# A change to a kernel

A Trainium2 kernel in raw Bass. Each change is traced through the code before it is run; then its result is given, and at the end why.

## The inputs

From the reference program:

~~~python
D_MODEL = 1024
BATCH = 1
SEQ = 1024
DEPTH = 2
DEC_BATCH = 8
DEC_SEQ = 1
PAST_LEN = 1024
PAGE_SIZE = 128
N_A_LAYERS = DEPTH // 2
N_B_LAYERS = DEPTH - N_A_LAYERS
D_RNN = D_MODEL
LRU_HEADS = 8
LRU_BLOCK = D_RNN // LRU_HEADS
LRU_CONV_W = 4
LRU_C = 8.0
N_HEADS = 16
HEAD_DIM = 64
N_KV_HEADS = 4
GROUP = N_HEADS // N_KV_HEADS
Q_WIDTH = N_HEADS * HEAD_DIM
L_CMP = 32
D_CMP = 16
CMP_HIDDEN = 128
L_SEL = 64
TOP_N = 8
WINDOW = 512
Q_BLOCK = 128
ROT_DIM = HEAD_DIM // 4
ROPE_THETA = 500000.0
N_KV_SLOTS = 4
D_FF = 3 * D_MODEL
FFN_CONV_W = 3
N_MOD = 6
EPS = 1e-6
NEG_INF = -1e30
FORCED_SCORE = 1e6
kernel_name = 'hawk_nsa_yoco_decode_step'
~~~

The reference program's inputs, by name, type and shape:

~~~text
x_prompt: float32 [1, 1024, 1024]
x_sample: float32 [8, 1, 1024]
c_prompt: float32 [1, 1024]
c_sample: float32 [8, 1024]
cache_nsa_kv: float32 [80, 128, 4, 4, 64]
page_table: int32 [8, 8]
state_nsa_win: float32 [8, 512, 2, 4, 64]
state_lru_h: float32 [1, 8, 1024]
state_lru_conv: float32 [1, 8, 3, 1024]
state_ffn_conv: float32 [2, 8, 2, 6144]
w_mod: float32 [2, 1024, 6144]
b_mod: float32 [2, 6144]
g_norm: float32 [2, 4, 1024]
w_lru_in: float32 [1, 1024, 2048]
b_lru_in: float32 [1, 2048]
w_lru_conv: float32 [1, 4, 1024]
b_lru_conv: float32 [1, 1024]
w_lru_gate: float32 [1, 2, 8, 128, 128]
b_lru_gate: float32 [1, 2, 1024]
lru_lambda: float32 [1, 1024]
w_lru_out: float32 [1, 1024, 1024]
g_kv: float32 [1024]
w_mod_kv: float32 [1024, 2048]
b_mod_kv: float32 [2048]
w_kv: float32 [1024, 1536]
pe_cmp: float32 [2, 32, 64]
w_cmp1: float32 [2, 2048, 128]
b_cmp1: float32 [2, 128]
w_cmp2: float32 [2, 128, 64]
w_nsa_qg: float32 [1, 1024, 1072]
w_nsa_out: float32 [1, 1024, 1024]
w_ffn_in: float32 [2, 1024, 6144]
w_ffn_conv: float32 [2, 3, 6144]
b_ffn_conv: float32 [2, 6144]
w_ffn_out: float32 [2, 3072, 1024]
~~~

## The kernel

This version passes the check below. Parts that the changes do not touch are left out, as marked.

~~~python
import numpy as np
import concourse.bass as bass
from concourse import mybir
F32 = mybir.dt.float32
F32R = mybir.dt.float32r
I32 = mybir.dt.int32
ALU = mybir.AluOpType
ACT = mybir.ActivationFunctionType
AXX = mybir.AxisListType.X
ds = bass.ds
P = 128
D = 1024
KT = D // P
NPR = 1024
NS = 8
TOK = NPR + NS
# ... lines 17 to 23 left out
PAIRS = 4
CHUNKS = FT // PAIRS
LRU_W = 4
EPS = 1e-6
QT = NPR // P
# ... lines 29 to 32 left out
PAGES = 8
# ... lines 34 to 44 left out
PLACE = {slot: n for n, slot in enumerate(SLOTS)}
# ... lines 46 to 57 left out
def rolled(eng, first, last, body):
    body(first)
    if last - first == 2:
        body(first + 1)
    elif last - first > 2:
        with eng.Fori(first + 1, last) as i:
            body(i)
def build(nc, a, o):
# ... lines 66 to 90 left out
    ts = sb("ts", [P, KT, NS])
# ... lines 92 to 107 left out
    def view(name, region, shape, dt=F32, at_byte=0):
        assert at_byte + 4 * int(np.prod(shape[1:])) <= REG * 5
        return sb(name, shape, dt, offset=reg[region] + at_byte)
    def pack(names, region):
        out, off = {}, 0
        for n, shape, dt in names:
            out[n] = view(n, region, shape, dt, off)
# ... lines 115 to 117 left out
    X = view("X", 4, [P, KT, TOK])
    HA = [view("hA_hi", 1, [P, KT, TOK], F32R), view("hA_lo", 2, [P, KT, TOK], F32R)]
    SS = [view("s_hi", 0, [P, KT, TOK], F32R), view("s_lo", 3, [P, KT, TOK], F32R)]
    HB = [view("hB_hi", 2, [P, KT, WIDE], F32R), view("hB_lo", 3, [P, KT, WIDE], F32R)]
    OS = [view("o_lo", 2, [P, KT, TOK], F32R), view("o_hi", 3, [P, KT, TOK], F32R)]
    XQ = view("xq", 4, [P, KT * TOK + 16])
    QR = XQ[:, 0:KT * TOK].rearrange("p (k t) -> p k t", t=TOK)
    Y = view("gelu_y", 3, [P, KT, TOK])
    O1 = view("O1", 1, [P, KT, TOK])
    O0 = view("O0", 0, [P, KT, TOK])
    G = [view("g_hi", 1, [P, PAIRS, TOK], F32R), view("g_lo", 1, [P, PAIRS, TOK], F32R, REG // 2)]
    mw = [view(f"mw{i}", 1 + i // 2, [P, 4, 1024], F32, i % 2 * 16384) for i in range(4)]
    mrow = view("mrow", 3, [P, 4, 512])
    cT = view("cT", 3, [P, KT * NC], F32, 8192)
    def norm_bufs(region):
        return pack([(f"{n}_{region}", [P, TOK], F32) for n in ("sq0", "sq1", "t0", "t1", "h0", "h1")], region)
    NB = {r: norm_bufs(r) for r in (0, 1, 2)}
    WX = [(view(f"wx_hi{r}", r, [P, 1024], F32R, 16640), view(f"wx_lo{r}", r, [P, 1024], F32R, 20736)) for r in range(2)]
    F = pack([("ua", [P, WIDE + 2], F32), ("ub", [P, WIDE + 2], F32), ("wsum", [P, 48], F32), ("bq", [P, 2], F32), ("za", [P, TOK], F32), ("zb", [P, TOK], F32),
              ("gel", [P, TOK], F32), ("g32", [P, TOK], F32), ("fst", [P, 48, 2, NS], F32),
              ("fsc", [P, 48, NS], F32), ("utail", [P, 48, 10], F32)], 4)
    L = pack([("lu", [P, TOK + 3], F32), ("uc", [P, TOK], F32), ("hs", [P, TOK], F32), ("tr", [P, TOK], F32),
              ("ti", [P, TOK], F32), ("lq", [P, TOK], F32), ("am", [P, TOK], F32), ("gw", [P, 256], F32),
              ("lst", [P, KT, 3, NS], F32), ("lh0", [P, KT, NS], F32), ("lsc", [P, KT, NS], F32),
              ("ltail", [P, KT, 11], F32), ("hlast", [P, KT, NC], F32)], 4)
    def kvbuf(name, shape, dt, off):
        return view(name, 0, shape, dt, off)
    K2 = [kvbuf("k2_k", [P, 8, 4, 64], F32, 0), kvbuf("k2_v", [P, 8, 4, 64], F32, 8192)]
    KH = [kvbuf("k_sel", [P, 2, NPR], F32, 16384), kvbuf("k_win", [P, 2, NPR], F32, 24576)]
    VT = [kvbuf("v_sel", [P, QT, 256], F32, 49152), kvbuf("v_win", [P, QT, 256], F32, 57344)]
    kb = [kvbuf(f"kb{i}", [P, WIDE], F32, 33024 + 4192 * i) for i in range(2)]
    kx = kvbuf("kx", [P, WIDE], F32, 33024 + 2 * 4192)
    perm = kvbuf("perm", [P, P], F32, 65536)
    aw = [wbase]
    def awbuf(name, shape, dt=F32):
        ap = sb(name, shape, dt, offset=aw[0])
        aw[0] += (4 * int(np.prod(shape[1:])) + 31) // 32 * 32
        assert aw[0] <= wbase + 24576
        return ap
    selm = awbuf("selm", [P, 4, QT, 16])
    gtok = awbuf("gtok", [P, QT, 48])
    gsmp = awbuf("gsmp", [NS, 48])
    wmask = awbuf("wmask", [P, 640])
    pt = [awbuf(f"pt{i}", [P, 2, 512]) for i in range(2)]
    mt2 = [view("mt2_even", 3, [P, 2, NPR]), view("mt2_odd", 3, [P, 2, NPR], F32, 8192)]
    qpk, qsw = kvbuf("qpk", [P, TOK], F32, 33024), kvbuf("qsw", [P, TOK], F32, 33024 + 4192)
# ... lines 164 to 169 stand in the diff
    C = pack([("w1k", [P, 16, P], F32), ("w1v", [P, 16, P], F32), ("w2", [P, 2, 64], F32), ("pe", [P, 64], F32),
              ("hid", [P, 2, 4, 64], F32), ("kc", [P, 2, 2, 64], F32), ("vc", [P, 2, P], F32),
              ("cadd", [P, QT, 64], F32), ("cmul", [P, QT, 64], F32), ("m1", [P, QT, 16], F32), ("m2", [P, QT, 16], F32),
              ("im0", [P, 2, 64], F32), ("im", [P, 2, 2, 4, 16], F32), ("top", [P, 8, 8], F32), ("im2", [P, 2, 4, 16], F32), ("imt", [P, 2, 2, 64], F32),
              ("cm", [P, 8], F32), ("cs", [P, 8], F32), ("ct", [P, 4, P], F32)], 3)
    C["b1c"] = misc[:, 6:8]
    OC = view("oc", 2, [P, KT, TOK])
    vall = view("vall", 0, [P, NS, PAGES, 256])
    sbuf_s = [view(f"pages{i}", 3 + i, [P, PAGES, 768]) for i in range(2)]
    skw = [view(f"kwin{i}", 3 + i, [P, 2, 512], F32, 24576) for i in range(2)]
    vwin = view("vwin", 3, [P, NS, 4, 256])
    pT = view("pT", 4, [P, 13, P])
    pnT = view("pnT", 4, [NS, 2, P], F32, 13 * 512)
    s_s = view("s_s", 4, [P, 1025], F32, 28672)
    wo_raw = view("wo_raw", 4, [P, 1024], F32, 8192)
    WO = (view("wo_hi", 4, [P, 1024], F32R, 12288), view("wo_lo", 4, [P, 1024], F32R, 16384))
    spot = [at[0]]
    at[0] = wbase + 24576
    def run_of(start, limit, items):
        off = start
        out = []
        for n, shape, dt in items:
            out.append(sb(n, shape, dt, offset=off))
            off += (4 * int(np.prod(shape[1:])) + 31) // 32 * 32
        assert off <= limit, (off, limit)
        return out
    (sw1k, sw2, sE, kcs, s_c, s_hm, s_smp, sg48, sgate, snm, ssum, sim_, stop_, sim2, ssel, pnew, ptab) = run_of(
        spots["rms"], spots["rms"] + 3 * 4128,
        [("sw1k", [P, 16, P], F32), ("sw2", [P, 2, 64], F32), ("sE", [NS, P], F32), ("kcs", [P, 2, 63], F32), ("s_c", [P, 64], F32),
         ("s_hm", [P, 16], F32), ("s_smp", [P, NS], F32), ("sg48", [P, 3, 16], F32), ("sgate", [P, 3], F32), ("snm", [P, 3], F32),
         ("ssum", [P, 3], F32), ("sim_", [P, 17], F32), ("stop_", [P, 8], F32), ("sim2", [P, 17], F32), ("ssel", [P, 17], F32),
         ("pnew", [P, 2, NS], F32), ("ptab", [1, NS * PAGES], I32)])
    aw0 = wbase
    vcs, qp0, qp1 = run_of(aw0 + 3776, aw0 + 16384, [("vcs", [P, NS, 256], F32), ("qpad0", [P, NS, 2, 32], F32),
                                                     ("qpad1", [P, NS, 2, 32], F32)])
    sw1v = sb("sw1v", [P, 16, P], offset=aw0 + 16384)
    qpad = [qp0, qp1]
    shid = sb("shid", [P, 2, 4, 64], offset=aw0)
    s_w = sb("s_w", [P, 513], offset=aw0 + 3776 + 2 * 8192)
    PA = nc.alloc_psum_tensor("PA", [P, NCH, 512], F32).ap()
    PB = nc.alloc_psum_tensor("PB", [P, NCH, 512], F32).ap()
    both = nc.alloc_psum_tensor("PCD", [P, 2, 512], F32).ap()
    PC, PD = both[:, 0, :], both[:, 1, :]
    PS = [PA, PB]
    S = {}
    def sem(n):
        if n not in S:
            S[n] = nc.alloc_semaphore(n)
        return S[n]
# ... lines 219 to 254 left out
    def add_bias(dve, d0, n, src, folded):
        t = d0 + FIRST
        dst = modT[:, t:t + n, :] if isinstance(d0, int) else modT[:, ds(t, n), :]
        bias = vec[:, t:t + n] if isinstance(d0, int) else vec[:, ds(t, n)]
        dve.wait_ge(sem("md_fold"), folded)
        dve.tensor_tensor(dst, src.rearrange("p (q c) -> p q c", c=NC), bias.unsqueeze(2).broadcast_to([P, n, NC]),
# ... lines 261 to 267 left out
    def mod_load(sp, p, tiles=mt):
        after(sp, sem("md_rows"), p)
        t = p * 2 + FIRST
        src = a["mw"][t:t + 2] if isinstance(p, int) else a["mw"][ds(t, 2)]
        sp.dma_start(tiles, src.rearrange("t p n -> p t n")).then_inc(sem("mt_in"), 16)
# ... lines 273 to 295 left out
    def square(act, n, k, src):
# ... lines 297 to 299 left out
        act.activation(c3(out) if src.ndim == 3 else out, src, ACT.Square).then_inc(sem("nsq_ready"), 1)
# ... lines 301 to 334 left out
    def ffn_act(act, l):
        E0, D0, t0 = FFN_EV[l], FFN_DONE[l], (T_FFN0, T_FFN1)[l]
        act.wait_ge(sem("x_spill"), (64, 192)[l])
        def pair(c, p, mod):
            n = c * PAIRS + (p + FT * l)
            for b, u in enumerate(("ua", "ub")):
# ... lines 341 to 365 left out
    def ffn_dve(dve, l):
# ... lines 367 to 386 left out
        def conv(c, p, n, f):
            for b, (u, z) in enumerate(((F["ua"], F["za"]), (F["ub"], F["zb"]))):
# ... lines 389 to 391 left out
                last = isinstance(c, int) and c == CHUNKS - 1 and p == PAIRS - 1 and b == 1
                if last:
# ... lines 394 to 418 left out
                if not last:
# ... lines 420 to 445 left out
        def sums_out(c, first):
            for n in range(KT):
                dve.wait_ge(sem("tile_done"), c * 16 + (D0 + 10 + n + 1 if not (first == "last") else D0 + 8 + n + 1))
                ps = PS[(D0 + n) % 2][:, :, 0:CH]
                dst = c3(O0[:, n, :])
                dve.tensor_tensor(dst, dst, ps, ALU.add).then_inc(sem("sum_out"), 1)
                if first == "last" and n >= 2:
                    acc_add(dve, (3, 7)[l], n - 1)
            if first == "last":
# ... lines 455 to 479 left out
        sums_out(CHUNKS - 1, "last")
        dve.drain()
    def ffn_pe(pe, tile, norm_tiles, l):
        t0 = (T_FFN0, T_FFN1)[l]
        E0, V0, D0 = FFN_EV[l], 48 * l, FFN_DONE[l]
        def products(ws, ps, acts, k, w0, first, last):
            whi, wlo = w_hi[ws], w_lo[ws]
            for n, (w, x) in enumerate(((whi, acts[0]), (whi, acts[1]), (wlo, acts[0]))):
                for c in range(NCH):
                    mm = pe.matmul(PS[ps][:, c, 0:CH], w[:, w0:w0 + P], x[:, k, c * CH:(c + 1) * CH],
                                   start=(first and n == 0), stop=(last and n == 2))
# ... lines 491 to 624 left out
    def kv_dve(dve):
# ... lines 626 to 637 left out
        def used(n):
            kind, t = n // 2, n % 2
            if kind < 2:
                for half in range(2):
                    for par in range(2):
                        src = kb[n % 2][half * 64:half * 64 + 64, 0:NPR].rearrange("p (n m two) -> p m n two", m=8, two=2)
                        cp = dve.tensor_copy(K2[kind][par * 64:par * 64 + 64, :, 2 * t + half, :], src[:, :, :, par])
                cp.then_inc(sem("kb_used"), 1)
# ... lines 646 to 677 left out
        dve.tensor_tensor(ts, X[:, :, NPR:TOK], msamp(7), ALU.mult)
# ... lines 679 to 690 left out
    def edge_hi(dve, shift):
        dve.tensor_copy(HB[0][:, :, NPR:TOK], ts)
# ... lines 693 to 695 left out
    def edge_lo(dve, shift):
        dve.tensor_tensor(HB[1][:, :, NPR:TOK], ts, HB[0][:, :, NPR:TOK].bitcast(F32), ALU.subtract)
# ... lines 698 to 716 left out
    def q_hi(act, first, last):
        for k in range(first, last):
# ... lines 719 to 744 left out
    def gates_pe(pe):
        pe.wait_ge(sem("gate_tanh"), 1)
        for i in range(QT):
# ... lines 748 to 763 left out
    def q_dve(dve):
# ... lines 765 to 775 left out
        dve.tensor_copy(ts, QR[:, :, NPR:TOK]).then_inc(sem("ts_kept"), 1)
# ... lines 777 to 781 left out
        dve.tensor_scalar(flat(gtok), PC[:, 0:QT * 48], 0.5, 0.5, ALU.mult, ALU.add)
        dve.tensor_scalar(gsmp, PD[0:NS, 0:48], 0.5, 0.5, ALU.mult, ALU.add).then_inc(sem("gates_ready"), 1)
        dve.drain()
    def compress_pe(pe, kv, first, last):
        out = PB[:, kv, 0:260].rearrange("p (g c) -> p g c", c=65)
        for m in range(first, last):
# ... lines 788 to 797 left out
    def stage_c_pe(pe):
# ... lines 799 to 824 left out
        def scores(u):
            t, i = u // QT, u % QT
            if u >= 2:
                pe.wait_ge(sem("sc_read"), u - 1)
            for r in range(4):
                mm = pe.matmul(blocks(PA[:, u % 2, r * P:(r + 1) * P], i), QR[:, t * 4 + r, i * P:(i + 1) * P],
# ... lines 831 to 842 left out
        for u in range(16):
            t = u // QT
# ... lines 845 to 867 left out
    def stage_c_act(act):
# ... lines 869 to 877 left out
        def exps(u):
            sc = blocks(pbuf[u % 2][:, 0:512], u % QT)
# ... lines 880 to 882 left out
        for u in range(16):
            t, i = u // QT, u % QT
# ... lines 885 to 926 left out
    def stage_c_dve(dve):
        dve.wait_ge(sem("cmp_mm"), 4)
        for half in range(2):
            hs = slice(64 * half, 64 * half + 64)
            cp = dve.tensor_copy(C["kc"][hs, :, half, 0:63], PA[hs, 0, 0:126].rearrange("p (t n) -> p t n", n=63))
        cp.then_inc(sem("cmp_ready"), 1)
# ... lines 933 to 936 left out
        def masked(u):
            i = u % QT
# ... lines 939 to 942 left out
        def highest(u):
            dve.tensor_reduce(C["cm"], blocks(PA[:, u % 2, :], u % QT), AXX, ALU.max)
        def lowered(u):
            i = u % QT
# ... lines 947 to 959 left out
        for u in range(16):
            t, i = u // QT, u % QT
# ... lines 962 to 985 left out
            if u == 0:
                dve.wait_ge(sem("cmp_mm"), 6)
                for half in range(2):
                    vs = slice(64 * half, 64 * half + 63)
                    cp = dve.tensor_copy(C["vc"][vs, :, 64 * half:64 * half + 64],
                                         PB[vs, 2, 0:128].rearrange("p (t n) -> p t n", n=64))
                cp.then_inc(sem("cmp_ready"), 1)
# ... lines 993 to 1011 left out
            if u % 4 < 2 and u >= 4:
                drop_four(dve, (u - 4) // QT, (u - 4) % QT // 4 * 4, u % 4)
# ... lines 1014 to 1024 left out
        elif step == 1:
            dve.tensor_tensor(qsw, qsw, sinT, ALU.mult)
        else:
            dve.tensor_tensor(qpk, qpk, qsw, ALU.add).then_inc(sem("q_turned"), 1)
        dve.drain()
    def pack_out(sp, t):
        sp.wait_ge(sem("q_scaled"), 4 * (t + 1))
        four = slice(4 * t, 4 * t + 4)
        for h in range(2):
            sp.dma_start(q_dram[0].rearrange("(n h d) c -> h d n c", h=2, d=16)[h][:, four],
                         QR[64 * h:64 * h + 16, four]).then_inc(sem("qpk_out"), 16)
            for half in range(2):
                to = q_dram[1].rearrange("(n h a d) c -> h a d n c", h=2, a=2, d=8)[h][1 - half][:, four]
                sp.dma_start(to, QR[64 * h + 8 * half:64 * h + 8 * half + 8, four]).then_inc(sem("qpk_out"), 16)
    def tables_in(sp):
        sp.wait_ge(sem("kb_rotated"), 4)
        for dst, src in ((cosT, a["cos_packed"]), (sinT, a["sin_packed"])):
            sp.dma_start(dst, src).then_inc(sem("qpk_in"), 16)
    def pack_in(sp, t):
        if t == 0:
            sp.wait_ge(sem("kb_used"), 12)
            sp.wait_ge(sem("kb_out0"), 16 * 6)
            sp.wait_ge(sem("kb_out1"), 16 * 6)
        else:
            sp.wait_ge(sem("qpk_turned0"), 16)
        sp.wait_ge(sem("qpk_out"), 16 * 6 * (t + 1))
        for i, dst in enumerate((qpk, qsw)):
            sp.dma_start(dst, q_dram[i][t * P:(t + 1) * P]).then_inc(sem("qpk_in"), 16)
    def turned_out(act, t):
        act.wait_ge(sem("q_turned"), t + 1)
        act.dma_start(q_dram[2][t * P:(t + 1) * P], qpk).then_inc(sem(f"qpk_turned{t}"), 16)
    def turned_back(act, t):
        act.wait_ge(sem(f"qpk_turned{t}"), 16)
        act.wait_ge(sem("sc_done"), 8 * (t + 1))
        act.wait_ge(sem("ts_kept"), 1)
# ... lines 1060 to 1066 stand in the diff
    GROUPS, LAST_GROUP, FIRST_GROUP, UNIT_END, SLOT, EVICTED = [], [], [], [], [], []
    _pos, _owner = 0, [None] * RING
    for _j, (_r, _t, _i) in enumerate(BLOCKS):
        _tiles = []
        for _b in range(2):
            _kt = branch_tiles(_i, _b)
            if _pos + len(_kt) > RING:
                _pos = 0
            SLOT.append(_pos)
            _tiles += [(_b, _k, _pos + _n) for _n, _k in enumerate(_kt)]
            _pos += len(_kt)
            UNIT_END.append(None)
        FIRST_GROUP.append(len(GROUPS))
        for _p in range(0, len(_tiles), 4):
            _g = _tiles[_p:_p + 4]
            EVICTED.append(max([_owner[_x] + 1 for _, _, _x in _g if _owner[_x] is not None], default=0))
            for _b, _k, _x in _g:
                _owner[_x] = len(GROUPS)
                UNIT_END[2 * _j + _b] = len(GROUPS)
            GROUPS.append((_j, _g))
        LAST_GROUP.append(len(GROUPS) - 1)
    NG = len(GROUPS)
    NU = 2 * len(BLOCKS)
    def runs(g, split_diagonal):
        j, tiles = GROUPS[g]
        i = BLOCKS[j][2]
        out = []
        for n, (b, k, x) in enumerate(tiles):
            if out and out[-1][0] == b and not (split_diagonal and b == 0 and k == i):
                out[-1][4] += 1
            else:
                out.append([b, k, x, n, 1])
        return out
    def att_pe(pe):
        pe.wait_ge(sem("sc_read"), 16)
        pe.wait_ge(sem("ct_ready"), 16)
        pe.wait_ge(sem("oc_done"), 16)
        pe.wait_ge(sem("md_add"), 18)
# ... lines 1105 to 1111 stand in the diff
                for half in range(2):
                    hs = slice(64 * half, 64 * half + 64)
                    mm = pe.matmul(PS[half][:, g % 2, n * P:(n + w) * P], QR[hs, r + 4 * t, i * P:(i + 1) * P],
                                   KH[b][hs, t, k * P:(k + w) * P], start=True, stop=True, skip_group_check=True)
            mm.then_inc(sem("s_done"), 1)
        def transposes(g):
            j, tiles = GROUPS[g]
            pe.wait_ge(sem("p_ready"), 2 * (2 * j + tiles[-1][0]) + 2)
            after(pe, sem("pt_ready"), g)
            for half in range(2):
                for n, (b, k, x) in enumerate(tiles):
                    for e in range(2):
                        q = slice(64 * e, 64 * e + 64)
                        c = (half * len(tiles) + n) * 64
                        mm = pe.transpose(PCD[e][:, c:c + 64], ring[half][q, x * P:(x + 1) * P], ident[q, q])
            mm.then_inc(sem("t_done"), 1)
        def values(g):
            j, tiles = GROUPS[g]
            r, t, i = BLOCKS[j]
            if g == FIRST_GROUP[j]:
                after(pe, sem("oc_added"), j - 1)
            pe.wait_ge(sem("pt_ready"), g + 1)
            for n, (b, k, x) in enumerate(tiles):
                for half in range(2):
                    mm = pe.matmul(PS[j % 2][64 * half:64 * half + 64, 2, 0:P],
                                   VT[b][:, k, t * P + 64 * half:t * P + 64 * half + 64],
                                   flat(pt[g % 2])[:, (half * len(tiles) + n) * P:(half * len(tiles) + n + 1) * P], start=(b == 0 and k == 0),
                                   stop=(b == 1 and k == i), skip_group_check=True)
            mm.then_inc(sem("pv_done"), 1)
        for s in range(NG + LAG + 1):
            if 0 <= s - LAG < NG:
                transposes(s - LAG)
            if s < NG:
                scores(s)
            if 0 <= s - LAG - 1:
# ... lines 1147 to 1151 left out
    def att_act(act):
# ... lines 1153 to 1157 left out
        def exps(u):
            n = len(branch_tiles(BLOCKS[u // 2][2], u % 2)) * P
            for half in range(2):
                act.wait_ge(sem("max_done"), 2 * UNIT_END[u] + half + 1)
                p = ring[half][:, SLOT[u] * P:SLOT[u] * P + n]
                act.activation(p, p, ACT.Exp, bias=nmx[:, u % 16, half:half + 1], scale=-1.0,
                               accum_out=psm[:, u % 16, half:half + 1]).then_inc(sem("exp_done"), 1)
        for s in range(NG + LAG):
            if 0 <= s - LAG:
                copy_out(s - LAG)
            for u in range(NU):
                if UNIT_END[u] == s - 1:
                    exps(u)
        act.drain()
    def att_dve(dve):
        def maxima(g):
            j, tiles = GROUPS[g]
            r, t, i = BLOCKS[j]
            dve.wait_ge(sem("s_done"), g + 1)
            for half in range(2):
                if half == 0:
                    after(dve, sem("t_done"), EVICTED[g])
                    dve.memset(dmark, 0.0)
                for b, k, x, n, w in runs(g, True):
                    ps, pb = PS[half][:, g % 2, n * P:(n + w) * P], ring[half][:, x * P:(x + w) * P]
                    nm = nmx[:, (2 * j + b) % 16, half:half + 1]
                    first = 3e38 if k == branch_tiles(i, b)[0] else nm
                    if b == 0 and k < i:
                        v3 = lambda ap: ap.rearrange("p (j k) -> p j k", k=64)
                        m = selm[:, 2 * t + half, i, 2 * k:2 * (k + w)].unsqueeze(2).broadcast_to([P, 2 * w, 64])
                        mx = dve.tensor_tensor_reduce(v3(pb), v3(ps), m, -SCALE, first, ALU.add, ALU.min, nm)
                    else:
                        c0 = 640 - (i + 1 - k) * P
                        mx = dve.tensor_tensor_reduce(pb, ps, wmask[:, c0:c0 + w * P], -SCALE, first, ALU.add, ALU.min, nm)
                    dve.drain()
                mx.then_inc(sem("max_done"), 1)
        def add(j):
            r, t, i = BLOCKS[j]
# ... lines 1196 to 1201 stand in the diff
                    dve.wait_ge(sem("exp_done"), 2 * (u + 1))
                    dve.reciprocal(psm[:, u % 16, :], psm[:, u % 16, :]).then_inc(sem("sum_inverted"), 1)
            if s == 10:
                rank_four(dve, 1, 4)
            if s in (12, 14):
                drop_four(dve, 1, 4, (s - 12) // 2)
            if s - LAG - 2 in LAST_GROUP:
                add(LAST_GROUP.index(s - LAG - 2))
            if s < NG:
                maxima(s)
        dve.drain()
    def stage_c_pool(pool):
        for u in range(16):
            t, i = u // QT, u % QT
            pb = pbuf[u % 2]
            pool.wait_ge(sem("pc_done"), u + 1)
            if u >= 2:
                pool.wait_ge(sem("ctr_done"), u - 1)
            if i < 2:
                pool.memset(pb[:, 512:1024], 0.0)
                pool.drain()
            pool.tensor_tensor(blocks(pb[:, 512:1024], i), blocks(pb[:, 0:512], i),
                               gtok[:, i, t * 8:t * 8 + 8].unsqueeze(2).broadcast_to([P, 8, seen(i)]), ALU.mult).then_inc(sem("pg_ready"), 1)
    def att_pool(pool):
        for u in range(NU):
            r, t, i = BLOCKS[u // 2]
            b = u % 2
            n = len(branch_tiles(i, b)) * P
            pool.wait_ge(sem("sum_inverted"), u + 1)
            pool.tensor_tensor(pmark, zero[0:1], zero[0:1], ALU.add)
            for half in range(2):
                gate = 16 + (2 * b + t) * 8 + 2 * r + half
                p = ring[half][:, SLOT[u] * P:SLOT[u] * P + n]
                pool.tensor_scalar(p, p, gtok[:, i, gate:gate + 1], psm[:, u % 16, half:half + 1],
                                   ALU.mult, ALU.mult).then_inc(sem("p_ready"), 1)
# ... lines 1237 to 1239 left out
    FILL = (PAGES + 1) * 16
    def new_rows(pe, s, b, out, rhs_of):
        q = s // 2
        for t in range(2):
            mm = pe.matmul(out, qpad[b][:, s, t, :], rhs_of(t), start=(s % 2 == 0 and t == 0), stop=(s % 2 == 1 and t == 1),
# ... lines 1245 to 1248 left out
    def smp_pe(pe):
        pe.wait_ge(sem("oc_added"), 64)
        pe.wait_ge(sem("smp_in"), 16 * 7)
        def rows(bank, c0, n, s):
            q = 32 * (s // 2)
            return bank[q:q + 32, c0:c0 + n]
# ... lines 1255 to 1260 left out
        for s in range(NS + 1):
            if s < NS:
                big = sbuf_s[s % 2]
                pe.wait_ge(sem(f"page_in{s % 2}"), FILL * (s // 2 + 1))
# ... lines 1265 to 1267 left out
                for kv in range(2):
                    for m in range(16):
                        rhs = big[:, :, kv * 256 + (m % 8) * 32:kv * 256 + (m % 8) * 32 + 32].rearrange("p j (g b) -> p j g b", b=8)
                        dst = out[kv][:, :, 1:65] if m < 8 else out[kv][:, :, 0:64]
                        mm = pe.matmul(dst.rearrange("p g (j b) -> p j g b", b=8), (sw1k if kv == 0 else sw1v)[:, m, :],
# ... lines 1273 to 1287 left out
            if s < NS:
                for t in range(2):
                    keys = [(PB[:, 0, :], s // 2, skw[s % 2][:, t, :])]
                    keys += [(PA[:, c, :], turned(s // 2, c), big[:, 4 * c:4 * c + 4, 512 + t * P:512 + (t + 1) * P]) for c in range(2)]
                    for bank, q, rhs in keys:
                        mm = pe.matmul(bank[32 * q:32 * q + 32, :], qpad[1][:, s, t, :], rhs, start=(s % 2 == 0 and t == 0),
# ... lines 1294 to 1327 left out
        pe.wait_ge(sem("vall_in"), 16 * NS * PAGES)
        pe.wait_ge(sem("pT_half"), 1)
        pe.wait_ge(sem("pT_ready"), 1)
        for k in range(PAGES):
            value_rows(k, lambda cs: pT[:, k, cs], lambda s: vall[:, s, k, :], False, False)
        value_rows(0, lambda cs: pnT[:, 0, cs], lambda s: v_new[0:NS, 0, :], False, True).then_inc(sem("so_mm"), 1)
    def out_first(pe):
        whi, wlo = WO
        def terms(k, c):
            for n, (w, x) in enumerate(((whi, OS[1]), (whi, OS[0]), (wlo, OS[1]))):
# ... lines 1338 to 1355 left out
    def smp_act(act):
        def keys_out(q):
            act.wait_ge(sem("page_used"), 2 * q + 2)
            for c in range(2):
                p = 32 * turned(q, c)
                act.activation(s_s[32 * q:32 * q + 32, c * 512:(c + 1) * 512], PA[p:p + 32, c, :], ACT.Copy).then_inc(sem("keys_out"), 1)
        for s in range(NS):
            act.wait_ge(sem("shid_done"), s + 1)
            if s:
                act.wait_ge(sem("skc_done"), s)
            for kv in range(2):
                gl = act.activation(shid[:, kv, :, 0:63], hidden(PB[:, 1 + kv, :]), ACT.Gelu_apprx_tanh,
                                    bias=C["b1c"][:, kv:kv + 1])
            gl.then_inc(sem("shid_ready"), 1)
            if s >= 2 and s % 2 == 0:
                keys_out(s // 2 - 1)
        keys_out(NS // 2 - 1)
        for n, (buf, w) in enumerate(((s_c, 63), (s_w, 513), (s_s, 1025))):
            if n == 2:
                act.wait_ge(sem("sT_done"), 1)
                act.activation(pT[:, 8:12, :].rearrange("p k n -> p (k n)"), PC, ACT.Copy)
                act.activation(pnT[:, 1, :], PB[0:NS, 1, P:2 * P], ACT.Copy).then_inc(sem("pT_early"), 1)
                act.wait_ge(sem("sT_done"), 2)
                act.activation(pT[0:64, 12, :], PD[0:64, 0:P], ACT.Copy).then_inc(sem("pT_early"), 1)
            act.wait_ge(sem("sneg_ready"), n + 1)
            act.activation(buf[:, 0:w], buf[:, 0:w], ACT.Exp, bias=snm[:, n:n + 1], scale=SCALE if n < 2 else -1.0,
                           accum_out=ssum[:, n:n + 1]).then_inc(sem("sexp_done"), 1)
        act.wait_ge(sem("sT_done"), 3)
        act.activation(pT[:, 0:4, :].rearrange("p k n -> p (k n)"), PA[:, 0, :], ACT.Copy).then_inc(sem("pT_half"), 1)
        act.wait_ge(sem("vwin_used"), 1)
        for k in range(KT):
            act.activation(OS[1][:, k, 0:NPR], OC[:, k, 0:NPR], ACT.Copy).then_inc(sem("o_hi"), 1)
        act.wait_ge(sem("so_copied"), 1)
        act.activation(OS[1][:, :, NPR:TOK], OC[:, :, NPR:TOK], ACT.Copy).then_inc(sem("o_hi"), 1)
    def smp_dve(dve):
# ... lines 1391 to 1404 stand in the diff
            dve.tensor_copy(kcs, PC[:, 0:126].rearrange("p (t n) -> p t n", n=63))
            dve.tensor_copy(vcs[0:63, s, :], PD[0:63, 0:256]).then_inc(sem("skc_ready"), 1)
        dve.drain()
        def shifted(n, buf, w):
            dve.drain()
            dve.tensor_reduce(snm[:, n:n + 1], buf[:, 0:w], AXX, ALU.max)
            dve.drain()
            dve.tensor_scalar(snm[:, n:n + 1], snm[:, n:n + 1], -SCALE, None, ALU.mult).then_inc(sem("sneg_ready"), 1)
        def normalised(n, buf, w, gate):
            dve.wait_ge(sem("sexp_done"), n + 1)
            dve.reciprocal(ssum[:, n:n + 1], ssum[:, n:n + 1])
            dve.drain()
            return dve.tensor_scalar(buf[:, 0:w], buf[:, 0:w], ssum[:, n:n + 1], gate, ALU.mult, ALU.mult)
        dve.wait_ge(sem("ss_done"), 1)
        dve.memset(s_c[:, 63:64], 0.0)
        dve.tensor_copy(s_c[:, 0:63], PA[:, 2, 64:127])
        shifted(0, s_c, 63)
        dve.tensor_copy(s_w[:, 1:512], PB[:, 0, 1:512])
        dve.memset(s_w[:, 0:1], NEG)
        dve.tensor_copy(s_w[:, 512:513], PA[:, 2, 1:2])
        shifted(1, s_w, 513)
        dve.wait_ge(sem("sgate_mm"), 1)
        for b in range(3):
            dve.tensor_tensor(sg48[:, b, :], PD[:, 256 + b * 16:272 + b * 16], s_hm, ALU.mult)
        dve.drain()
        dve.tensor_reduce(sgate, sg48, AXX, ALU.add)
        dve.drain()
        dve.tensor_scalar(s_s[:, 1024:1025], PA[:, 2, 0:1], -SCALE, None, ALU.mult)
        dve.tensor_scalar(snm[:, 2:3], PA[:, 2, 0:1], -SCALE, None, ALU.mult)
        normalised(0, s_c, 63, 1.0).then_inc(sem("pc_ready"), 1)
        normalised(1, s_w, 513, sgate[:, 2:3])
        dve.drain()
        dve.tensor_scalar(pnew[:, 1, :], s_smp, s_w[:, 512:513], None, ALU.mult).then_inc(sem("sp_ready"), 1)
        dve.wait_ge(sem("simp_mm"), 1)
        dve.tensor_scalar(s_c[:, 0:63], s_c[:, 0:63], sgate[:, 0:1], None, ALU.mult).then_inc(sem("sp_ready"), 1)
# ... lines 1440 to 1462 left out
        dve.drain()
        dve.memset(dmark, 0.0).then_inc(sem("pT_ready"), 1)
        def low(k, cols):
            src = OC[:, :, cols] if k is None else OC[:, k, cols]
            hi = OS[1][:, :, cols] if k is None else OS[1][:, k, cols]
            dst = OS[0][:, :, cols] if k is None else OS[0][:, k, cols]
            dve.tensor_tensor(dst, src, hi.bitcast(F32), ALU.subtract).then_inc(sem("o_ready"), 1)
        for k in range(5):
            dve.wait_ge(sem("o_hi"), k + 1)
            low(k, slice(0, NPR))
        dve.wait_ge(sem("so_mm"), 1)
        dve.tensor_copy(s_w[:, 0:512].rearrange("p (a n) -> p a n", n=256), PB[:, 0:3:2, 0:256]).then_inc(sem("so_rows"), 1)
        for k in range(5, KT):
            dve.wait_ge(sem("o_hi"), k + 1)
            low(k, slice(0, NPR))
        dve.wait_ge(sem("so_done"), 1)
        rows4 = PC.rearrange("p (a t s x) -> p a t s x", a=2, t=2, s=2)
        for t in range(2):
            for half in range(2):
                hs = slice(64 * half, 64 * half + 64)
                for par in range(2):
                    x0 = 48 * par + 8 * t + 4 * half
                    dst = OC[hs, 4 * t:4 * t + 4, NPR + par:TOK:2].rearrange("p r (a s) -> p a s r", a=2)
                    cp = dve.tensor_copy(dst, rows4[hs, :, t, :, x0:x0 + 4])
        cp.then_inc(sem("so_copied"), 1)
        dve.wait_ge(sem("o_hi"), KT + 1)
        dve.drain()
        low(None, slice(NPR, TOK))
        dve.drain()
    def smp_sp(sp):
        sp.wait_ge(sem("sel_ready"), 4)
        sp.wait_ge(sem("oc_done"), 16)
        for t in range(2):
            sp.wait_ge(sem(f"q_back{t}"), 32)
        sp.dma_start(ptab, a["page_table"]).then_inc(sem("ptab_in"), 16)
# ... lines 1498 to 1505 stand in the diff
            if s == 1:
                sp.wait_ge(sem("oc_added"), 64)
# ... lines 1508 to 1517 stand in the diff
            sp.dma_start(vwin[:, s, :, :].rearrange("p k n -> p (k n)"), a["vwin"][s]).then_inc(sem("vwin_in"), 16)
    @block.sync
    def _(sp):
        for dst, src in ((cT, a["cT"]), (vec, a["vec"]), (fold, a["fold"]), (ident, a["ident"])):
            sp.dma_start(dst, src).then_inc(sem("const_in"), 16)
        for q in range(4):
            sp.dma_start(X[:, 2 * q:2 * q + 2, :].rearrange("p k t -> p (k t)"),
                         a["xT"][:, 2 * q * TOK:(2 * q + 2) * TOK]).then_inc(sem(f"x_in{q}"), 16)
        for b in range(4):
            sp.dma_start(mw[b], a["mw"][4 * b:4 * b + 4].rearrange("t p n -> p t n")).then_inc(sem(f"mw_in{b}"), 16)
        def tile_load(t, b):
            after(sp, sem("w_split"), t - 1)
            src = a["w"][t] if isinstance(t, int) else a["w"][ds(t, 1)].rearrange("o p n -> (o p) n")
            sp.dma_start(w_raw[b], src).then_inc(sem(f"w_in{b}"), 16)
        def stream(t0, t1):
            n = (t1 - t0) // 2
            if n:
                rolled(sp, 0, n, lambda i: [tile_load(i * 2 + t0 + c, (t0 + c) % 2) for c in range(2)])
            if (t1 - t0) % 2:
                tile_load(t1 - 1, (t1 - 1) % 2)
        tile_load(0, 0)
        tile_load(1, 1)
        mod_load(sp, 0)
        sp.wait_ge(sem("t_ready"), 8)
        sp.wait_ge(sem("h_ready"), 8)
        sp.dma_start(L["lst"].rearrange("p a b c -> p (a b c)"), a["lst"]).then_inc(sem("st_in"), 16)
        sp.dma_start(L["lh0"].rearrange("p a b -> p (a b)"), a["lh0"]).then_inc(sem("st_in"), 16)
        def gate_weights(j):
            after(sp, sem("gate_mm"), j * 3)
            src = a["gw"][j] if isinstance(j, int) else a["gw"][ds(j, 1)].rearrange("o p n -> (o p) n")
            sp.dma_start(L["gw"], src).then_inc(sem("gw_in"), 16)
        gate_weights(0)
        tile_load(2, 0)
        tile_load(3, 1)
        with sp.Fori(1, KT) as j:
# ... lines 1553 to 1604 left out
        for dst, src in ((cosT, a["cos"]), (sinT, a["sin"])):
            sp.dma_start(dst, src).then_inc(sem("rope_in"), 16)
# ... lines 1607 to 1622 left out
        for dst, n in ((C["cadd"], "cadd"), (C["cmul"], "cmul"), (C["m1"], "m1"), (C["m2"], "m2"), (wmask, "wmask")):
            sp.dma_start(flat(dst), a[n]).then_inc(sem("att_in"), 16)
# ... lines 1625 to 1648 left out
    def _(pool):
# ... lines 1650 to 1666 left out
        def ffn_splits(t0, d0):
# ... lines 1668 to 1671 left out
            for i, d in enumerate((-1, 0, 2, 4)):
# ... lines 1673 to 1693 left out
    def _(act):
# ... lines 1695 to 1697 left out
        act.activation(sp2, ts[:, :, 0], ACT.Exp).then_inc(sem("exp_lam"), 1)
        def squares(n, src, ready):
            b = NB[NREG[n]]
            for k in range(KT):
# ... lines 1702 to 1705 left out
                act.activation(b[f"sq{k % 2}_{NREG[n]}"], src[:, k, :], ACT.Square).then_inc(sem("sq_ready"), 1)
# ... lines 1707 to 1715 left out
        def modulate(n, dst, scale, shift):
            b = NB[NREG[n]]
            for k in range(KT):
                act.wait_ge(sem("t_ready"), k + 1)
                t, h = b[f"t{k % 2}_{NREG[n]}"], b[f"h{k % 2}_{NREG[n]}"]
                act.activation(dst[0][:, k, 0:NPR], t[:, 0:NPR], ACT.Identity, bias=mcol(shift, k), scale=mcol(scale, k))
# ... lines 1722 to 1840 left out
    def _(pe):
# ... lines 1842 to 1848 left out
        def tile(t, ws, ps, acts, K=KT, kw=P, off=0, h0=None, between=None, hs="h_ready", width=CH, freed=None):
            whi, wlo = (w_hi[ws], w_lo[ws]) if isinstance(ws, int) else ws
            for k in range(K):
                if h0 is not None:
                    pe.wait_ge(sem(hs), h0 + k + 1)
                w0 = k * kw + off
                for n, (w, x) in enumerate(((whi, acts[0]), (whi, acts[1]), (wlo, acts[0]))):
# ... lines 1856 to 1880 left out
        def norm_tiles(t, p0, hn, evicted, n):
# ... lines 1882 to 1886 left out
            def terms(b, k, pairs, first, last):
                for i, (w, x) in enumerate(pairs):
                    for c in range(NCH):
                        mm = pe.matmul(PS[(p0 + b) % 2][:, c, 0:CW], w[(t + b) % 2][:, k * P:(k + 1) * P],
                                       x[:, k, c * CW:(c + 1) * CW], start=(first and i == 0), stop=last)
# ... lines 1892 to 1923 left out
        def first_tiles(t, p0, hn, evicted, between):
            def terms(b, k, pairs, thirds, first, last):
                for n, (w, x) in enumerate(pairs):
                    for c in thirds:
                        mm = pe.matmul(PS[(p0 + b) % 2][:, c, 0:CW], w[(t + b) % 2][:, k * P:(k + 1) * P],
                                       x[:, k, c * CW:(c + 1) * CW], start=(first and n == 0), stop=last)
# ... lines 1930 to 1968 left out
        def lru_pair(j):
            for b in range(2):
# ... lines 1971 to 1974 left out
                first = isinstance(j, int) and j == 0
                tile(None, b, b, HA, h0=0 if first and b == 0 else None,
                     between=None if first or b else lambda c: gate_chunk(j - 1, c))
# ... lines 1978 to 1982 left out
        def out_terms(n, k, thirds=range(NCH)):
            for i, (w, x) in enumerate(((w_hi[n], SS[0]), (w_hi[n], SS[1]), (w_lo[n], SS[0]))):
# ... lines 1985 to 2049 left out
    def _(dve):
# ... lines 2051 to 2059 left out
        dve.tensor_scalar(ts[:, :, 1], lam, -1.0, 0.0, ALU.mult, ALU.max)
        dve.scalar_tensor_tensor(ts[:, :, 0], lam, -1.0, lam, ALU.mult, ALU.min).then_inc(sem("lru_prep"), 1)
        dve.wait_ge(sem("exp_lam"), 1)
        y, y2, acc = ts[:, :, 2], ts[:, :, 3], ts[:, :, 4]
# ... lines 2064 to 2080 left out
        dve.scalar_tensor_tensor(sp2, ts[:, :, 1], 2.0, acc, ALU.mult, ALU.add)
# ... lines 2082 to 2089 left out
        def normed_samples(src, r=rms[:, NPR:TOK]):
            dve.tensor_tensor(ts, src[:, :, NPR:TOK], r.unsqueeze(1).broadcast_to([P, KT, NS]), ALU.mult)
            dve.drain()
        def modulate(n, src, dst, scale, shift):
# ... lines 2094 to 2100 left out
            normed_samples(src)
            dve.tensor_tensor(ts, ts, msamp(scale), ALU.mult)
            dve.drain()
            dve.tensor_tensor(ts, ts, msamp(shift), ALU.add)
            dve.drain()
            dve.tensor_copy(dst[0][:, :, NPR:TOK], ts)
            dve.drain()
            dve.tensor_tensor(dst[1][:, :, NPR:TOK], ts, dst[0][:, :, NPR:TOK].bitcast(F32), ALU.subtract)
            for k in range(KT + 1):
                if k < KT:
                    if k >= 2:
                        dve.wait_ge(sem("hi_done"), k - 1)
                    dve.tensor_tensor(b[f"t{k % 2}_{NREG[n]}"][:, 0:NPR], src[:, k, 0:NPR], rms[:, 0:NPR],
                                      ALU.mult).then_inc(sem("t_ready"), 1)
                if k >= 1:
                    dve.wait_ge(sem("hi_done"), k)
                    dve.tensor_tensor(dst[1][:, k - 1, 0:NPR], b[f"h{(k - 1) % 2}_{NREG[n]}"][:, 0:NPR],
                                      dst[0][:, k - 1, 0:NPR].bitcast(F32), ALU.subtract).then_inc(sem("h_ready"), 1)
            dve.drain()
        def residual(r, n, src, gate, scale=None, shift=None):
# ... lines 2121 to 2129 left out
            normed_samples(src, PB[:, 2, P - NS:P])
            dve.tensor_tensor(ts, ts, msamp(gate), ALU.mult)
            dve.drain()
            dve.tensor_tensor(X[:, :, NPR:TOK], X[:, :, NPR:TOK], ts, ALU.add)
            if n < 7:
                dve.wait_ge(sem("row_out"), n + 1)
            def weighted(k):
                dve.tensor_tensor(b[f"t{k % 2}_{NREG[n]}"][:, 0:NPR], src[:, k, 0:NPR], rows, ALU.mult)
# ... lines 2138 to 2143 left out
            if scale is not None:
                dve.tensor_tensor(ts, X[:, :, NPR:TOK], msamp(scale), ALU.mult)
# ... lines 2146 to 2154 left out
            if scale is not None:
                dve.tensor_tensor(HB[1][:, :, NPR:TOK], ts, HB[0][:, :, NPR:TOK].bitcast(F32), ALU.subtract)
# ... lines 2157 to 2159 left out
                dve.tensor_tensor(ts, X[:, :, NPR:TOK], X[:, :, NPR:TOK], ALU.mult)
                dve.drain()
                dve.tensor_reduce(rms[:, NPR:TOK], ts.rearrange("p k s -> p s k"), AXX, ALU.add).then_inc(sem("edge_lo"), 1)
# ... lines 2163 to 2168 left out
        for k in (1, 2):
            dve.tensor_tensor(ts, L["lst"][:, :, k, :], vb("w_lru_conv", 8 * k, KT, NS), ALU.mult)
            dve.drain()
            dve.tensor_tensor(tmp, tmp, ts, ALU.add)
# ... lines 2173 to 2199 left out
        def lru_state(j):
            q, am, hs = L["lq"], L["am"], L["hs"]
            dve.wait_ge(sem("root_ready"), j + 1)
            dve.tensor_tensor(q, q, rms, ALU.mult).then_inc(sem("root_used"), 1)
            dve.tensor_tensor(ts[:, 0, :], am[:, NPR:TOK], kslice(L["lh0"], j), ALU.mult)
            dve.drain()
            dve.tensor_tensor_scan(hs[:, 0:NPR], am[:, 0:NPR], q[:, 0:NPR], 0.0, ALU.mult, ALU.add)
            dve.tensor_tensor(hs[:, NPR:TOK], q[:, NPR:TOK], ts[:, 0, :], ALU.add).then_inc(sem("lq_used"), 1)
            dve.drain()
            dve.tensor_copy(kslice(L["hlast"], j), hs[:, NPR - 1:TOK])
            dve.drain()
            dve.tensor_tensor(hs, hs, kslice(Y, j), ALU.mult)
            dve.drain()
            dve.tensor_copy(kslice(SS[0], j), hs)
            dve.drain()
            dve.tensor_tensor(kslice(SS[1], j), hs, kslice(SS[0], j).bitcast(F32), ALU.subtract).then_inc(sem("s_ready"), 1)
            dve.drain()
        def lru_tail():
            j = KT - 1
            tr, ti, q, am, uc, hs = (L[n] for n in ("tr", "ti", "lq", "am", "uc", "hs"))
# ... lines 2220 to 2231 left out
            for c in range(NCH):
# ... lines 2233 to 2236 left out
                if c == NCH - 1:
                    dve.tensor_tensor(ts[:, 0, :], am[:, NPR:TOK], kslice(L["lh0"], j), ALU.mult)
                dve.drain()
                dve.tensor_tensor_scan(hs[:, ps], am[:, ps], q[:, ps], hs[:, c * CH - 1:c * CH] if c else 0.0, ALU.mult, ALU.add)
                if c == NCH - 1:
                    dve.tensor_tensor(hs[:, NPR:TOK], q[:, NPR:TOK], ts[:, 0, :], ALU.add)
                    dve.drain()
                    dve.tensor_copy(kslice(L["hlast"], j), hs[:, NPR - 1:TOK])
                dve.drain()
                y = kslice(Y, j)
                dve.tensor_tensor(y[:, cs], hs[:, cs], y[:, cs], ALU.mult)
# ... lines 2248 to 2315 left out
def _constants():
# ... lines 2317 to 2332 left out
    q = np.arange(P)[:, None, None] + P * np.arange(QT)[None, :, None]
# ... lines 2334 to 2353 left out
def _layout(I):
# ... lines 2355 to 2395 left out
    a["pages"] = np.concatenate(by_block + [c[:, :, 2].reshape(NPHYS, P, 2, 2, 64).transpose(0, 3, 4, 2, 1).reshape(NPHYS, P, 256)], 2)
    a["pages_v"] = c[:, :, 3].reshape(NPHYS, P, 256)
# ... lines 2398 to 2400 left out
    a["page_table"] = A("page_table").reshape(1, NS * PAGES)
# ... lines 2402 to 2438 left out
~~~

## The check

Each version is built for the chip and then run in the instruction-level simulator with its race detector on. The run must end, and the outputs must be finite and agree with the reference within bounds. A version can fail by a data race, a semaphore race, a deadlock, NaN or inf, wrong values, a read of memory that it has not written, or a refusal by the build. The simulator fills memory that was never written with NaN and refuses most reads of bytes that still belong to an earlier tile. The race detector takes semaphore waits and drains, with what follows from them, as order. Queue order serves between TensorE's matmuls and transposes, except in the row-tile case below; on another engine it does not order a compute instruction's write after an earlier compute instruction's read, whatever the distance. It also counts as data races, when nothing orders them, two engines on one PSUM bank and 32-partition quadrant, reads included; two matmuls from different row tiles of one tiling mode into one bank and quadrant; and two Pool instructions in which different Q7 cores both read or both write the same 16 partitions, the cores being counted from each operand's start partition. A wait on an engine's compute instruction covers its earlier compute instructions. Most reads of SBUF or PSUM bytes last written under another tensor's name are refused, padding included.

## Change 1, to the kernel above

~~~diff
--- before.py
+++ after.py
@@ -164,6 +164,7 @@
     mr2 = kvbuf("mr2", [P, 2, P], F32, 41376)
     csil2, fold2 = kvbuf("csil2", [P, 96], F32, 46016), kvbuf("fold2", [P, NC], F32, 46400)
     nmx, psm = awbuf("nmx", [P, 16, 2]), awbuf("psm", [P, 16, 2])
+    q_keep = view("q_keep", 3, [P, 4, NS], F32, 33024)
     RING = 32
     ring = [kvbuf(f"ring{h}", [P, RING * P], F32, 32768 * h) for h in range(2)]
     pbuf = [kvbuf(f"pbuf{i}", [P, NPR], F32, 4096 * i) for i in range(2)]
@@ -1060,7 +1061,8 @@
         for h in range(2):
             act.dma_start(QR[64 * h:64 * h + 16, 4 * t:4 * t + 4, :],
                           q_dram[2][t * P:(t + 1) * P].rearrange("(n h d) c -> h d n c", h=2, d=16)[h]).then_inc(sem(f"q_back{t}"), 16)
-    BLOCKS = [(r, t, i) for r in range(4) for t in range(2) for i in range(QT)]
+    BLOCKS = [(r, t, i) for t in range(2) for r in range(4) for i in range(QT)]
+    HALF = len(BLOCKS) // 2
     LAG = 5
     def branch_tiles(i, b):
         return list(range(0 if b == 0 else max(0, i - 4), i + 1))
@@ -1105,7 +1107,7 @@
         pe.wait_ge(sem("qpk_turned1"), 16)
         def scores(g):
             r, t, i = BLOCKS[GROUPS[g][0]]
-            if g == FIRST_GROUP[QT * t]:
+            if g == FIRST_GROUP[HALF * t]:
                 pe.wait_ge(sem(f"q_back{t}"), 32)
             after(pe, sem("max_done"), 2 * (g - 1))
             for b, k, x, n, w in runs(g, False):
@@ -1196,6 +1198,8 @@
             dve.wait_ge(sem("pv_done"), LAST_GROUP[j] + 1)
             dst = OC[:, r + 4 * t, i * P:(i + 1) * P]
             dve.tensor_tensor(dst, dst, PS[j % 2][:, 2, 0:P], ALU.add).then_inc(sem("oc_added"), 1)
+        dve.wait_ge(sem("q_back0"), 32)
+        dve.tensor_copy(q_keep, QR[:, 0:4, NPR:TOK]).then_inc(sem("q_kept"), 1)
         for s in range(NG + LAG + 2):
             for u in range(NU):
                 if UNIT_END[u] == s - 2:
@@ -1391,14 +1395,15 @@
         for b in range(2):
             dve.memset(flat(qpad[b]), 0.0)
         dve.drain()
-        for b, src in enumerate((ts, QR[:, :, NPR:TOK])):
+        for b in range(2):
             for par in range(2):
                 for t in range(2):
                     for half in range(2):
                         hs = slice(64 * half, 64 * half + 64)
                         c0 = 16 * par + 8 * t + 4 * half
-                        cp = dve.tensor_copy(qpad[b][hs, par:NS:2, t, c0:c0 + 4],
-                                             src[hs, 4 * t:4 * t + 4, par:NS:2].rearrange("p r s -> p s r"))
+                        rows4 = ts[hs, 4 * t:4 * t + 4, par:NS:2] if b == 0 else \
+                            QR[hs, 4:8, NPR + par:TOK:2] if t else q_keep[hs, :, par:NS:2]
+                        cp = dve.tensor_copy(qpad[b][hs, par:NS:2, t, c0:c0 + 4], rows4.rearrange("p r s -> p s r"))
             cp.then_inc(sem("qpad_ready"), 1)
         for s in range(NS):
             dve.wait_ge(sem("skc_done"), s + 1)
@@ -1498,8 +1503,8 @@
         for dst, n in ((sw1k, "w1k"), (sw1v, "w1v"), (sw2, "w2"), (perm, "rowsum"), (sE, "rows"), (s_hm, "head_of_row"), (s_smp, "sample_of_row")):
             sp.dma_start(flat(dst), a[n]).then_inc(sem("smp_in"), 16)
         sp.wait_ge(sem("ptab_in"), 16)
-        def pages(s, src, dst, name):
-            for j in range(PAGES):
+        def pages(s, src, dst, name, first=0, last=PAGES):
+            for j in range(first, last):
                 page = sp.value_load(ptab[0:1, s * PAGES + j:s * PAGES + j + 1], min_val=0, max_val=NPHYS - 1)
                 sp.dma_start(dst(j), a[src][ds(page, 1)].rearrange("o p n -> (o p) n")).then_inc(sem(name), 16)
         for s in range(NS):
@@ -1508,10 +1513,16 @@
                 sp.wait_ge(sem("qpad_ready"), 2)
             if s >= 2:
                 sp.wait_ge(sem("page_used"), s - 1)
-            pages(s, "pages", lambda j: sbuf_s[s % 2][:, j, :], f"page_in{s % 2}")
+            pages(s, "pages", lambda j: sbuf_s[s % 2][:, j, :], f"page_in{s % 2}", 5 if s == 1 else 0)
             sp.dma_start(flat(skw[s % 2]), a["kwin"][s]).then_inc(sem(f"page_in{s % 2}"), 16)
+            if s == 0:
+                sp.wait_ge(sem("s_done"), LAST_GROUP[HALF - 1] + 1)
+                sp.wait_ge(sem("q_kept"), 1)
+                pages(1, "pages", lambda j: sbuf_s[1][:, j, :], "page_in1", 0, 5)
+                for early in (2, 3):
+                    pages(early, "pages_v", lambda j: vall[:, early, j, :], "vall_in", 0, 4)
             if s >= 1:
-                pages(s - 1, "pages_v", lambda j: vall[:, s - 1, j, :], "vall_in")
+                pages(s - 1, "pages_v", lambda j: vall[:, s - 1, j, :], "vall_in", 4 if s - 1 in (2, 3) else 0)
         pages(NS - 1, "pages_v", lambda j: vall[:, NS - 1, j, :], "vall_in")
         sp.wait_ge(sem("page_used"), NS - 1)
         for s in range(NS):
~~~

### Trace

1. Hunks in order.
(a) `q_keep`: new view, region 3, byte 33024, [P, 4, NS], 128 bytes.
(b) `BLOCKS` becomes t outer, then r, then i; `HALF` = 32.
(c) `scores` waits `q_back{t}` at `FIRST_GROUP[HALF * t]`.
(d) `att_dve` waits `q_back0` for 32, copies the sample columns of QR rows 0 to 3 into `q_keep` and increments `q_kept`.
(e) The `qpad` build takes b=1, t=0 from `q_keep` and b=1, t=1 from QR rows 4 to 7.
(f) `pages` gets `first` and `last`.
(g) `smp_sp` loads pages 0 to 4 of sample 1 and value pages 0 to 3 of samples 2 and 3 early; the later loads skip them.

2. Block order. Before, j = 16r + 8t + i; now j = 32t + 8r + i. Is the ring layout disturbed? `SLOT`, `UNIT_END`, `EVICTED` and the groups depend only on i, and both orders run i = 0..7 eight times. All numbers are as before; only the (r, t) labels move. `PS[j % 2]` and `nmx[:, u % 16]` follow j and are unchanged. `OC[:, r + 4 * t, ...]`, `gate` and `KH[b][hs, t, ...]` take their labels from the block, so each head still meets its own data.

3. Wait for turned queries. `r, t, i = BLOCKS[GROUPS[g][0]]`: g = `FIRST_GROUP[0]` has t=0 and waits `q_back0`. g = `FIRST_GROUP[32]` has t=1 and waits `q_back1`. Blocks 1 to 31 all have t=0, so no t=1 score runs before its wait.

4. Selection masks. `rank_four(dve, 1, 4)` at s=10 and `drop_four(dve, 1, 4, ...)` at s=12 and 14 fill t=1, i=4..7. Their first use was block 12; it is now block 36, so later. For t=0, `drop_four` ran in stage C: u=4,5 gives (0,0), u=8,9 gives (0,4), u=12,13 gives (1,0). The t=0 masks now used through block 31 are complete.

5. Could `dve.wait_ge(sem("q_back0"), 32)` hang? `turned_back(act, 0)` waits `qpk_turned0`, `sc_done` 8 and `ts_kept`, whose producers lie before attention. PE needed the same value before group 0, and DVE's first `maxima(0)` needed `s_done` 1. DVE does nothing between that others need for `q_back0`. Two DMAs give exactly 32, so the wait takes the full count.

6. The copy itself. `q_keep` [P,4,8] and `QR[:, 0:4, NPR:TOK]` [P,4,8] agree, fp32, both SBUF, one input. Partitions 0..15 and 64..79 come from the returned DMAs, which the wait covers. The other partitions were already visible to DVE when it copied the same columns into `ts` in `q_dve`.

7. Where does `q_keep` lie? Region 3 plus 33024 would be the start of QR if regions were 33024 apart. `REG` is in a left-out line. HB, however, is `[P, KT, WIDE]` at regions 2 and 3, live together, with region 4's X live beside it (`residual` reads X while writing HB). So the spacing must be at least 32*WIDE bytes. `kb` pitch 4192 bounds WIDE at 1048. Three equal chunks of CW make WIDE a multiple of 3 above 1032. The 128 bytes need WIDE >= 1036: even CW 346 gives 1038 and 192 spare bytes. Only CW=345 would be short, with 96 bytes. The exact value is not printed, and this stays the open risk.

8. Other users of those bytes. `sbuf_s[0]` ends at 24576, `skw[0]` at 28672, `vwin` at 32768, pack C at about 31.8 KB, `o_hi` at 33024. HB_lo may cover them, but its projections precede QR and attention. Between the copy and the `qpad` read no printed view writes there. The reader is on the same DVE queue, with `dve.drain()` between after the `qpad` memset.

9. The `qpad` build. For t=1, `QR[hs, 4:8, NPR + par:TOK:2]` is [64,4,4]; for t=0 `q_keep[hs, :, par:NS:2]` is [64,4,4]; both turn to [64,4,4] like the destination. For b=0 the source is `ts`, as before. QR rows 4..7 must be turned: DVE's `add` waited `pv_done` for blocks past 32, and PE waited `q_back1` before those. `qpad_ready` still rises once per b, to 2.

10. Early key pages. A page of `sbuf_s[1]` is 768*4 = 3072 bytes, so pages 0..4 end at 15360. QR rows 0..3 occupy 0..16512, so rows 4..7 are untouched. Who still reads rows 0..3? The t=0 scores end with block 31, and SP waits `s_done` for `LAST_GROUP[31] + 1`; a matmul increment covers earlier PE work. The DVE copy is covered by `q_kept`. Reads by `pack_out` are covered by SP's own `qpk_out` waits, and the write-back DMAs by `q_back{t}` 32 at the top of `smp_sp`. The only former late reader, the b=1 t=0 pad, now reads `q_keep`.

11. Remaining pages 5..7 cover 15360..24576 and touch QR rows 3 to 5. They are issued at s=1 after `oc_added` 64 and `qpad_ready` 2. `skw[1]` at 24576 is issued there as well. `page_in1` gets 5 + 3 + 1 = 9 increments of 16, which is `FILL` = 144, and PE waits for all of it. The next user of that semaphore, s=3, is held by `page_used` 2.

12. Early value pages. `vall` has 8192 bytes per sample: sample 2 pages 0..3 are 16384..20480, sample 3 pages 0..3 are 24576..28672. `k_sel` t=0 is 16384..20480 and `k_win` t=0 is 24576..28672. Exactly the t=0 keys are replaced, whose last reader is block 31's scores. Ring 0 ends at 16384, ring 1 starts at 32768, and the t=1 keys start at 20480 and 28672. No live byte is touched.

13. Counts of `vall_in`: early 4 + 4; samples 2 and 3 later give 4 each; the other six give 8 each: 64 in all, so 1024 = `16 * NS * PAGES`. The later calls use `first` = 4 only for s-1 in (2, 3), so every page is loaded once. The printed wait takes the full total.

14. Could SP's new wait hang? It comes after the sample-0 loads, and all that attention needs of SP was issued earlier. The old code already held SP at s=1 for the whole attention, a stronger wait. `s_done` and `q_kept` depend on no SP action after this point. The `ptab` index for sample 1 is 8 + j, with `ptab_in` already waited.

15. Weighing. Order, counts and footprints of the early loads fit to the byte. The riskiest new access is the page load over QR rows 0..3, closed by `sp.wait_ge(sem("s_done"), LAST_GROUP[HALF - 1] + 1)` together with `q_kept`. The remaining doubt is the unprinted spacing behind region 3; should it be short, `q_keep` would damage QR columns that PE reads. HB's width makes spare room likely. The forecast is a pass.

Verdict before the run: it passes the check (chance of passing: 85 in 100).

### Result

The version passed the check. It also gave the right result on a Trainium2 chip.

## Why change 1 passed

A near version read memory that it had not written, or went out of bounds:

~~~text
RuntimeError: Attempt to read data for sbuf tensor q_keep_165 (id: 122) accessed memory that's potentially conflicting with
  - qpad1_221 (line 73, 
~~~

From that version to this one:

~~~diff
--- before.py
+++ after.py
@@ -165,5 +165,5 @@
     csil2, fold2 = kvbuf("csil2", [P, 96], F32, 46016), kvbuf("fold2", [P, NC], F32, 46400)
     nmx, psm = awbuf("nmx", [P, 16, 2]), awbuf("psm", [P, 16, 2])
-    q_keep = awbuf("q_keep", [P, 4, NS])
+    q_keep = view("q_keep", 3, [P, 4, NS], F32, 33024)
     RING = 32
     ring = [kvbuf(f"ring{h}", [P, RING * P], F32, 32768 * h) for h in range(2)]
~~~

The easiest place to break was `q_keep`, which must hold the t=0 sample queries from the start of attention until the `qpad` build, while pages 0 to 4 of sample 1 overwrite QR rows 0 to 3. The line that keeps it right is `q_keep = view("q_keep", 3, [P, 4, NS], F32, 33024)`.

The near version used `awbuf`. The buffers before it (2048 + 1536 + 192 + 2560 + 2·4096 + 2·128 bytes) put it at `wbase` + 14784 to 14912. `qp1` starts at 3776 + 8192 + 2048 = 14016 and ends at 16064, so `dve.memset(flat(qpad[b]), 0.0)` overwrote `q_keep` just before it was read. The message names exactly `q_keep` and `qpad1`. The rule, from the check and the message, is that most reads of bytes last written under another name are refused.

At 33024 in region 3, the bytes lie past `sbuf_s[0]`, `skw[0]` and pack C. The early loads are safe because SP waits `s_done` for `LAST_GROUP[HALF - 1] + 1` and `q_kept`, after t=0 scores were grouped first. The value pages cover 16384 to 20480 and 24576 to 28672, the t=0 halves of `k_sel` and `k_win`. The region spacing is not printed; the chip's right result fits with it being wide enough.

The trace in hindsight. The forecast was right. Steps 7 to 12 decided it: the place of `q_keep`, its life up to the `qpad` read, and the footprints of the early loads. The numbers recount: 9 increments of 16 make 144, 64 page loads make 1024, and `sbuf_s[1]` pages 0 to 4 end at 15360 against QR rows 0 to 3 ending at 16512. Step 7 rested on the left-out region spacing and `WIDE` and on a guess at the chunk width; the pass settles that `q_keep` damages nothing read later in that run. Step 14 rested on left-out SP lines for what attention needs of SP; the finished run settles that too.

To carry over. When a value is saved aside so that its source can be overwritten early, add up the byte range of the new buffer against every view written between the save and its last read, including buffers that the reading code clears first.
